# A change to a kernel

A Trainium2 kernel in Tile. Each change is traced through the code before it is run; then its result is given, and at the end why.

## The inputs

From the reference program:

~~~python
D_MODEL = 1024
BATCH = 1
SEQ = 256
DEPTH = 2
CHUNK = 64
N_META = 16
N_A_LAYERS = DEPTH // 2
N_B_LAYERS = DEPTH - N_A_LAYERS
D_RNN = 3 * D_MODEL // 2
N_LRU_BLOCKS = 16
LRU_BLOCK = D_RNN // N_LRU_BLOCKS
LRU_C = 8.0
CONV_A_WIDTH = 4
N_FOX_HEADS = 16
FOX_HEAD_DIM = D_MODEL // N_FOX_HEADS
Q_BLOCK = 128
D_FF = ((8 * D_MODEL // 3 + 255) // 256) * 256
CONV_F_WIDTH = 3
DN_ALPHA = (2 * DEPTH) ** 0.25
DN_BETA = (8 * DEPTH) ** -0.25
LN_EPS = 1e-5
D_FF_2 = 2752
HEAD_DIM = 64
HEAD_SLOTS = 16
NUM_BUCKETS = 32
T5_MAX_EXACT = 16
T5_MAX_DIST = 128
GATHER_Q_BLOCK = 32
RMS_EPS = 1e-6
NEG_INF = -1e30
MLA_HEADS = 8
MLA_NOPE = 64
MLA_ROPE = 32
MLA_V = 64
MLA_Q_LORA = 256
MLA_KV_LORA = 128
ROPE_THETA = 10000.0
NSA_HEADS = 8
NSA_GROUPS = 2
NSA_HPG = NSA_HEADS // NSA_GROUPS
NSA_CMP_LEN = 32
NSA_CMP_STRIDE = 16
NSA_CMP_HID = 256
NSA_SLC_BLOCK = 64
NSA_SLC_TOP = 8
NSA_WINDOW = 512
NSA_FORCED = 1e6
DIL_PAIRS = ((128, 1), (512, 4), (2048, 16))
DIL_HPG = 4
def setup_inputs(seed=0):
    out = dict(first_inputs(seed))
    for name, value in second_inputs(seed + 1).items():
        if name != "x":
            out[name + "_2"] = value
    return out
def setup_inputs(seed=0):
    import zlib
    import numpy as np
    out = dict(_drawn_inputs(seed))
    spreads = {}
    factors = {'a_conv_b': 2.803,
     'a_b_r': 8.0,
     'a_b_i': 8.0,
     'kv_f_b': 3.04,
     'f_conv_b': 6.01,
     'mla_q_norm_g_2': 8.0,
     'mla_kv_norm_g_2': 4.787,
     'mla_qk_g_2': 8.0,
     'nsa_cmp_pe_2': 3.775,
     'nsa_qk_g_2': 8.0,
     'dil_qk_g_2': 8.0,
     'moba_qk_g_2': 8.0}
    for name, (base, spread) in spreads.items():
        noise = np.random.default_rng([zlib.crc32(name.encode()), seed]).standard_normal(out[name].shape)
        drawn = base * np.exp(spread * noise) if base else spread * noise
        out[name] = jnp.asarray(drawn.astype(out[name].dtype))
    for name, factor in factors.items():
        out[name] = (out[name] * factor).astype(out[name].dtype)
    return out
~~~

## The kernel

This version passes the check below. Parts that the changes do not touch are left out, as marked.

~~~python
import math
import concourse.bass as bass
import concourse.tile as tile
from concourse import mybir
F32 = mybir.dt.float32
F32R = mybir.dt.float32r
AF = mybir.ActivationFunctionType
OP = mybir.AluOpType
AX = mybir.AxisListType
PSUM = bass.MemoryType.PSUM
DRAM = bass.MemoryType.DRAM
D = 1024
KC = 8
S = 256
NM = 16
L = S + NM
# ... lines 17 to 21 left out
class Kernel:
    def __init__(self, tc, a, out, dbg=None):
        self.tc, self.nc, self.a, self.out, self.dbg = tc, tc.nc, a, out, dbg
    def tile(self, shape, tag, dt=F32, bufs=None):
        self.n = getattr(self, "n", 0) + 1
        kw = {} if bufs is None else {"bufs": bufs}
        return self.sb.tile(list(shape), dt, tag=tag, name=f"{tag}_{self.n}", **kw)
    def psum(self, tag="s"):
        self.n = getattr(self, "n", 0) + 1
        return self.pp.tile([128, 512], F32, tag=tag, name=f"p{tag}_{self.n}")
# ... lines 32 to 42 left out
        mm(ps, wh, xh, start=start, stop=False)
        mm(ps, wh, xl, start=False, stop=False)
        mm(ps, wl, xh, start=False, stop=stop)
    def raw(self, src, k, w):
        parts = []
        step = min(k, 2048 // w)
        for k0 in range(0, k, step):
# ... lines 50 to 58 left out
            parts.append((k0, kn, t))
        return parts
    def wsplit(self, parts, k, c0, w=128):
# ... lines 62 to 66 left out
    def gemm_in(self, *args, **kw):
        for _ in self.gemm_steps(*args, **kw):
            pass
    def gemm_steps(self, W, cols, xh, xl, n0, n1, epilogue, first=False, tag="g"):
        kmax = W.shape[0] // 128
        for c0, w in cols:
            for m in range(w // 128):
                if m % 2 == 0:
                    b = min(256, w - m * 128)
                    parts = self.raw(W[:, c0 + m * 128 : c0 + m * 128 + b], kmax, b)
                hi, lo = self.wsplit(parts, kmax, (m % 2) * 128)
                if first and m < 4:
                    epilogue(c0 // 128 + m, self.first_tile(hi, lo))
                    yield
# ... lines 81 to 84 left out
                epilogue(c0 // 128 + m, ps)
                yield
    def first_tile(self, hi, lo):
        nc = self.nc
        xh, xl, T, mean, r = self.first
        ps = self.psum("g")[:, : T + 2]
        for k in range(KC):
            self.mm3(ps, hi[:, k, :], lo[:, k, :], xh[:, k, :], xl[:, k, :], k == 0, k == KC - 1)
# ... lines 93 to 99 left out
    def gemm_out(self, W, K, xs, epilogue, load=None, mid=None, before=None):
        nk = -(-K // 128)
        groups = [(k0, min(2, nk - k0)) for k0 in range(0, nk, 2)]
        for half in range(2):
            pss = [self.psum("g") for _ in range(4)]
            rawt = {}
            for k0, kn in groups:
                if k0 % 4 == 0:
# ... lines 108 to 113 left out
                    elif nfull:
                        self.nc.sync.dma_start(
                            t[:, :nfull, :],
                            W[r0 : r0 + nfull * 128, cs].rearrange("(k p) c -> p k c", p=128),
                        )
                    if r0 + nfull * 128 < r1:
                        self.nc.sync.dma_start(t[: r1 - r0 - nfull * 128, nfull, :], W[r0 + nfull * 128 : r1, cs])
# ... lines 121 to 134 left out
                if not last and k0:
                    self.ada(int(K > 2000 and (half, k0) in self.plan["out"]))
# ... lines 137 to 139 left out
                for m in range(4):
# ... lines 141 to 148 left out
                    if last:
                        epilogue(half * 4 + m, pss[m][:, : xh.shape[-1]])
# ... lines 151 to 153 left out
    def stage(self, st, pieces, eng=None):
# ... lines 155 to 165 left out
    def new_x(self, tags=("xh", "xl")):
        self.xh, self.xl = (self.tile([128, KC, L], t, F32R) for t in tags)
    def out_norm(self, W, K, xs, hp, T, gcol, bcol, x0, last=False, early=None, late=None, before=None):
# ... lines 169 to 172 left out
        st = {}
        fh = fl = None
        def open_ahead():
            nonlocal fh, fl
            fh, fl = (self.tile([128, KC, T + 2], t, F32R) for t in early)
# ... lines 178 to 194 left out
        def epi(m, ps):
# ... lines 196 to 226 left out
        self.gemm_out(W, K, xs, epi, mid=mid, before=before)
# ... lines 228 to 240 left out
        for c in range(KC):
            nc.gpsimd.tensor_sub(hp[:, c, :], hp[:, c, :], mb)
        r = self.rsqrt(v, self.eps_ln, 1e-5, T, "m1")
        if early:
            self.first = fh, fl, T, mb, r
# ... lines 246 to 248 left out
        for c0 in range(0, KC, 2):
            for c in (c0, c0 + 1):
                nc.vector.tensor_mul(hp[:, c, :], hp[:, c, :], r)
                g, b = gcol[:, c : c + 1], bcol[:, c : c + 1]
                if last:
                    nc.vector.tensor_scalar(x[:, c, :], hp[:, c, :], g, b, op0=OP.mult, op1=OP.add)
                    self.ahead_x(c)
                    self.squares(c)
# ... lines 257 to 272 left out
    def load_x(self):
        nc, a = self.nc, self.a
        x0 = self.big(0, [128, D])
        x1 = self.big(1, [128, D])
        x2 = self.big(2, [16, D])
# ... lines 278 to 282 left out
        for c in range(KC):
# ... lines 284 to 292 left out
    def busy(self, n):
        ps = self.psum("s")
        for _ in range(n):
            self.nc.tensor.matmul(ps[:, 0:128], self.onesD, self.onesD, start=True, stop=True)
    def recurrent(self):
# ... lines 298 to 347 left out
        def gates(sb):
# ... lines 349 to 355 left out
            for mc_ in range(3):
# ... lines 357 to 365 left out
                for g in range(2):
# ... lines 367 to 371 left out
                    th.append(o)
# ... lines 373 to 392 left out
        W = a["a_w_in"][0]
        blocks = [(0, 128), (128, 128), (256, 256), (512, 512), (1024, 512)]
        self.gemm_in(W, [(DR + c, w) for c, w in blocks], self.xh, self.xl, 0, L, rec_epi)
# ... lines 396 to 400 left out
        after = self.tile([128, 1], "after", bufs=1)
# ... lines 402 to 404 left out
        def gate_epi(m, ps):
            held.append((m, ps))
# ... lines 407 to 422 left out
        self.gemm_in(W, [(0, 512), (512, 256)], self.xh, self.xl, 0, L, gate_epi)
        def before(k0):
            if 2 <= k0 < 8:
                self.gemm_in(W, [(512 + k0 * 128, 256)], self.xh, self.xl, 0, L, gate_epi, tag="s")
# ... lines 427 to 445 left out
    def conv_ffn(self, layer):
# ... lines 447 to 452 left out
        T = L if full else S
# ... lines 454 to 460 left out
        W = a["f_w_in"][layer]
# ... lines 462 to 477 left out
        for c0 in range(0, DF1, 256):
            w = min(256, DF1 - c0)
            pg = self.raw(W[:, c0 : c0 + w], KC, w)
            pv = self.raw(W[:, DF1 + c0 : DF1 + c0 + w], KC, w)
            for j in range(w // 128):
                ys = []
                for parts, m in ((pg, c0 // 128 + j), (pv, 22 + c0 // 128 + j)):
                    hi, lo = self.wsplit(parts, KC, j * 128)
                    if c0 == 0:
                        ps = self.first_tile(hi, lo)
                    else:
                        ps = self.psum("g")[:, :N]
                        for k in range(KC):
                            self.mm3(ps, hi[:, k, :], lo[:, k, :], self.xh[:, k, n0:n1], self.xl[:, k, n0:n1], k == 0, k == KC - 1)
                    ys.append(conv(m, ps))
# ... lines 493 to 497 left out
            self.ada(int(c0 // 256 in self.plan["conv"]))
            if full and c0 // 256 in (0, 3, 6):
                next(bias, None)
# ... lines 501 to 508 left out
    def fox(self):
        nc, a = self.nc, self.a
        W = a["kv_w"]
        kT = self.big(0, [128, 8, L])
        qT = self.big(1, [128, 8, 258])
        V = self.big(2, [128, 2, D])
        VX = self.big(3, [128, 2, D])
# ... lines 516 to 540 left out
        def sg_epi(i, ps):
# ... lines 542 to 545 left out
            gated.append((m, y))
        def gate(n):
            while gated and gated[0][0] < n:
                m, y = gated.pop(0)
                nc.gpsimd.tensor_mul(y, y, O[:, m, :])
                self.split(oh[:, m, :], ol[:, m, :], y)
                last[0] = y
        for g in range(2):
            if g == 0:
                self.gemm_in(W, [(0, 512)], self.xh, self.xl, 0, L, k_epi, True)
# ... lines 556 to 560 left out
                wf = self.tile([128, KC, 16], "wf", bufs=1)
                nc.sync.dma_start(wf, W[:, 2048:2064].rearrange("(k p) c -> p k c", p=128))
# ... lines 563 to 565 left out
                for k in range(KC):
                    nc.tensor.matmul(ps[:16, :L], wf[:, k, :], self.x[:, k, :], start=k == 0, stop=k == KC - 1)
# ... lines 568 to 592 left out
                        nc.vector.tensor_sub(cr[b + 32 : b + 48, o0 : o0 + n], cc[:, :n], cr[b : b + 16, o0 : o0 + n])
                O = self.tile([128, 8, 258], "xh")
                oh = self.tile([128, 8, 258], "xl", F32R)
                ol = self.big(6, [128, 8, 258], F32R)
                pmTs = [self.tile([64, 256], f"m{2 + i}", bufs=1) for i in range(2)]
                for t in pmTs:
                    nc.gpsimd.memset(t, 0.0)
            if g == 0:
                self.gemm_in(Wq, [(0, 512)], self.xh, self.xl, 14, L, q_epi)
            self.gemm_in(W, [(1024 + 512 * g, 512)], self.xh, self.xl, 0, L, v_epi)
            vb(g)
            jobs = []
            for c in range(4 * g, 4 * g + 4):
                jobs += self.fox_pair(c, qT, kT, V, vbd, cr, eh, cmask, pmTs[c % 2], O)
            if g == 0:
                steps = (
# ... lines 609 to 620 stand in the diff
        for _ in sg:
            pass
        gate(8)
        self.warm(last[0])
        hp = self.big(0, [128, 8, 258])
        ln = self.col_ln
        self.out_norm(a["b_w_out"][0], D, lambda k: (oh[:, k, :], ol[:, k, :]), hp, 258, ln[:, 8:16], ln[:, 24:32], 14, early=("B1", "B2"))
    def fox_first(self, qT, kT, vM, cc, selL, maskL, O):
        nc = self.nc
        qb = self.tile([128, 8, 32], "e")
        qf = qb.rearrange("p c j -> p (c j)")
        nc.vector.memset(qb, 0.0)
        nc.vector.tensor_copy(self.diag(qf[0:64], 0), qT[0:64, :, 0:2])
        nc.vector.tensor_copy(self.diag(qf[64:128], 2), qT[64:128, :, 0:2])
        ps = self.psum("s")
        for c in range(KC):
            nc.tensor.matmul(ps[:32, :16], qb[:, c, :], kT[:, c, 0:16], start=c == 0, stop=False)
        nc.tensor.matmul(ps[:32, :16], selL, cc[:, 0:16], start=False, stop=True)
        yield
        pl = self.tile([32, 16], "e")
        st = self.tile([32, 2], "st")
        self.softmax(pl, ps[:32, :16], maskL, st[:, 0:1], st[:, 1:2])
        nc.vector.tensor_scalar_mul(pl, pl, st[:, 1:2])
        yield
# ... lines 645 to 648 left out
        yield
        ps = self.psum("s")
        for c in range(KC):
# ... lines 652 to 654 left out
    def fox_pair(self, c, qT, kT, V, vbd, cr, eh, cmask, pmT, O):
        nc = self.nc
        ctx = {}
        def S(hh):
# ... lines 659 to 667 left out
            st = self.tile([128, 4], "st")
# ... lines 669 to 698 left out
        return [(None, lambda hh=hh: S(hh), lambda hh=hh: F(hh), Vs if hh else None) for hh in range(2)]
# ... lines 700 to 709 left out
    def ada(self, n):
        nc, a = self.nc, self.a
        if n:
            self.ada_late()
        for _ in range(min(n, 72 - self.ada_i)):
            l, b = divmod(self.ada_i // 2, 18)
            k0 = 4 * (self.ada_i % 2)
            self.ada_i += 1
            t = self.tile([128, 4, 512], "raw")
            nc.sync.dma_start(
                t, a["ada_w_2"][l, k0 * 128 : (k0 + 4) * 128, b * 512 : b * 512 + 512].rearrange("(k p) c -> p k c", p=128)
            )
            if k0 == 0:
                self.ada_sum = self.tile([128, 512], "p")
            s = self.ada_sum
            for k in range(4):
                c = self.cact[:, k0 + k : k0 + k + 1]
                if k0 + k == 0:
                    nc.vector.tensor_scalar_mul(s, t[:, 0, :], c)
                else:
                    nc.vector.scalar_tensor_tensor(s, t[:, k, :], c, s, op0=OP.mult, op1=OP.add)
            if k0 == 0:
                continue
            self.late.append((self.ada_i + 1, 18 * l + b, lambda l=l, b=b, s=s: self.ada_sums(l, b, s)))
    def ada_sums(self, l, b, s):
# ... lines 735 to 741 left out
        nc.scalar.activation(e, ps[:, 0:128], AF.Copy, scale=float(D))
        def columns():
            ps = self.psum("s")
            self.transpose(ps[:, 0:128], e)
            nc.vector.tensor_add(
                self.mod[l][:, 4 * b : 4 * b + 4],
# ... lines 748 to 750 left out
        self.late.append((self.ada_i + 1, 18 * l + b, columns))
    def ada_late(self, unit=0):
        while self.late:
            k = next((k for k, (due, u, f) in enumerate(self.late) if u < unit or self.ada_i >= due), None)
# ... lines 755 to 757 left out
    def scales(self, l, n):
        self.ada((l * 3 + n + 1) * 12 - self.ada_i)
        self.ada_late((l * 3 + n + 1) * 6)
        mod = self.mod[l]
        G = self.tile([128, 8], "G")
        g0 = 64 + (l * 3 + n) * 8
        self.nc.vector.scalar_tensor_tensor(
            G, mod[:, n * 24 + 8 : n * 24 + 16], 1.0, self.col_ln[:, g0 : g0 + 8], op0=OP.add, op1=OP.mult
        )
        return G, mod[:, n * 24 : n * 24 + 8]
    def ahead(self, l, f):
# ... lines 769 to 771 left out
        xh, xl = (self.tile([128, KC, S + 2], t, F32R) for t in tags)
        b = sh.unsqueeze(2).to_broadcast([128, KC, 2])
        nc.vector.tensor_copy(xh[:, :, S:], b)
        nc.vector.tensor_sub(xl[:, :, S:], b, xh[:, :, S:])
        self.pre = G, sh, xh, xl, tags
    def ahead_x(self, m):
        G, sh, xh, xl, _ = self.pre
        x = self.X[:, m, :]
        self.nc.scalar.activation(xh[:, m, :S], x, AF.Copy, scale=G[:, m : m + 1])
        self.nc.vector.scalar_tensor_tensor(xl[:, m, :S], x, G[:, m : m + 1], xh[:, m, :S], op0=OP.mult, op1=OP.subtract)
    def modulate(self, G, sh, tags):
        nc = self.nc
        xh, xl = (self.tile([128, KC, S], t, F32R) for t in tags)
        ms = self.psum("s")
        for i, q in enumerate(self.sq):
            nc.tensor.matmul(ms[:, :S], self.onesD, q, start=i == 0, stop=i == len(self.sq) - 1)
        self.sq = []
        r = self.rsqrt(ms[:, :S], self.eps_rms, 1e-6, S, "m4")
        for c0 in range(0, KC, 2):
            t = self.tile([128, 2, S], "p")
            nc.vector.tensor_mul(t, self.X[:, c0 : c0 + 2, :], r.unsqueeze(1).to_broadcast([128, 2, S]))
# ... lines 793 to 800 left out
    def squares(self, m):
        q = self.tile([128, S], "e")
        self.nc.scalar.activation(q, self.X[:, m, :], AF.Square)
        if m == 0 or m > 5:
            self.sq.append(q)
        else:
            self.nc.gpsimd.tensor_add(self.sq[0], self.sq[0], q)
    def residual(self, gate, then):
        nc = self.nc
        if isinstance(then, tuple):
            self.ahead(*then)
        def epi(m, ps):
            x = self.X[:, m, :]
            nc.vector.scalar_tensor_tensor(x, ps, gate[:, m : m + 1], x, op0=OP.mult, op1=OP.add)
            if isinstance(then, tuple):
                self.ahead_x(m)
            if then:
                self.squares(m)
        return epi
    def swiglu(self, l, f):
# ... lines 821 to 824 left out
        nc.vector.tensor_scalar_mul(gate, self.mod[l][:, 48 * f + 16 : 48 * f + 24], 0.5)
        gb = {}
        def gs(k):
            rows = 64 if k == 21 else 128
            if k // 8 not in gb:
                gb[k // 8] = [
                    self.tile([128, 8, S], t, F32R) for t in (("B0", "B3"), ("B1", "B5"), ("B2", tags[1]))[k // 8]
# ... lines 832 to 834 left out
        W = a["ffn_w_in_2"][l, f]
        for c0 in range(0, DF2, 256):
            w = min(256, DF2 - c0)
            pa = self.raw(W[:, c0 : c0 + w], KC, w)
            pb = self.raw(W[:, DF2 + c0 : DF2 + c0 + w], KC, w)
            for j in range(-(-w // 128)):
                jw = min(128, w - j * 128)
                if jw == 128:
                    ops = [self.wsplit(p, KC, j * 128) for p in (pa, pb)]
                else:
                    hi = self.tile([128, KC, 128], "wh", F32R)
                    lo = self.tile([128, KC, 128], "wl", F32R)
# ... lines 847 to 854 left out
                for hi, lo in ops:
                    p = self.psum("g")[:, : xh.shape[-1]]
                    for k in range(KC):
                        self.mm3(p, hi[:, k, :], lo[:, k, :], xh[:, k, :], xl[:, k, :], k == 0, k == KC - 1)
                    ps.append(p)
                y = self.tile([128, S], "e")
                if c0 == 0:
                    v = self.tile([128, S], "e")
                    b = self.tile([128, 2], "ns")
                    for i, u in enumerate((y, v)):
                        nc.vector.tensor_copy(b[:, i : i + 1], ps[i][:, S : S + 1])
                        nc.vector.tensor_mul(u, ps[i][:, :S], r)
                    nc.scalar.activation(y, y, AF.Silu, bias=b[:, 0:1])
                    nc.vector.scalar_tensor_tensor(y, v, b[:, 1:2], y, op0=OP.add, op1=OP.mult)
                    hi, lo = gs(j)
                    self.split(hi, lo, y, lo_eng="pool")
                    continue
                nc.scalar.activation(y[:jw], ps[0][:jw], AF.Silu)
                if jw == 128:
                    nc.vector.tensor_mul(y, y, ps[1])
                else:
                    v = self.tile([128, S], "e")
                    nc.gpsimd.memset(v, 0.0)
                    nc.vector.tensor_copy(v[:jw], ps[0][jw : 2 * jw])
                    nc.vector.tensor_mul(y[:jw], y[:jw], v[:jw])
                hi, lo = gs(c0 // 128 + j)
                self.split(hi, lo, y[:jw], lo_eng="pool")
# ... lines 882 to 888 stand in the diff
        parts = self.raw(W[:, c0 : c0 + w] if len(W.shape) == 2 else W, k_n, w)
        for k0, kn, t in parts:
            for j0 in range(0, kn, step):
                jn = min(step, kn - j0)
                hi = self.tile([128, jn, w], "wh", F32R)
                lo = self.tile([128, jn, w], "wl", F32R)
                self.split(hi, lo, t[:, j0 : j0 + jn, :])
                for tt in range(2):
                    ts_ = slice(tt * 128, tt * 128 + 128)
                    for j in range(jn):
                        k = k0 + j0 + j
                        st, sp = k == 0, k == k_n - 1
# ... lines 901 to 906 stand in the diff
        nc = self.nc
        n = st.shape[-1]
        y = self.tile([128, n], "ns")
        t = self.tile([128, n], "ns")
        nc.scalar.activation(y, st, AF.Abs_reciprocal_sqrt, bias=self.eps_rms, scale=1.0)
        nc.vector.scalar_tensor_tensor(t, st, 1e-6, y, op0=OP.add, op1=OP.mult)
        nc.vector.scalar_tensor_tensor(t, t, -0.5, y, op0=OP.mult, op1=OP.mult)
        nc.vector.scalar_tensor_tensor(st, t, 1.5, y, op0=OP.add, op1=OP.mult)
    def head_ms(self, st, x):
        nc = self.nc
        sq = self.tile([128, x.shape[1], x.shape[2]], "p")
        nc.scalar.activation(sq, x, AF.Square, scale=x.shape[2] ** -0.5)
        nc.vector.tensor_reduce(out=st, in_=sq, op=OP.add, axis=AX.X)
    def pipeline(self, jobs, fill=None):
        n = len(jobs)
        for i in range(-2, n + 3):
# ... lines 923 to 929 stand in the diff
        P = self.tile([128, 384], "p")
        st = self.tile([128, 4], "st")
        for i, (sl, b) in enumerate(((slice(0, 128), b0), (slice(128, 384), b1))):
            mx, rd = st[:, 2 * i : 2 * i + 1], st[:, 2 * i + 1 : 2 * i + 2]
            self.softmax(P[:, sl], ps[:, sl], b, mx, rd)
            if gates is None:
                nc.vector.tensor_scalar_mul(P[:, sl], P[:, sl], rd)
            else:
                nc.vector.tensor_scalar(P[:, sl], P[:, sl], rd, gates[i], op0=OP.mult, op1=OP.mult)
        return P
    def flip_probs(self, P):
        return self.flip3(P[:, 0:128], P[:, 128:256], P[:, 256:384])
    def flip3(self, *srcs):
        ps = self.psum("s")
        for i, s in enumerate(srcs):
# ... lines 945 to 947 left out
        return pt
    def pv(self, ps, V0, V1, pt):
        mm = self.nc.tensor.matmul
        mm(ps[:, 0:128], V0, pt[:, 0:128], start=True, stop=True)
        mm(ps[:, 128:256], V0, pt[:, 128:256], start=True, stop=False)
        mm(ps[:, 128:256], V1, pt[:, 256:384], start=False, stop=True)
    def scores(self, qT, kT):
        ps = self.psum("s")
        mm = self.nc.tensor.matmul
        mm(ps[:, 0:128], qT[:, 0:128], kT[:, 0:128], start=True, stop=True)
        mm(ps[:, 128:384], qT[:, 128:256], kT, start=True, stop=True)
        return ps
    def even_mixer(self, l):
        nc, a = self.nc, self.a
        xh, xl, _ = self.modulate(*self.scales(l, 1), ("xh", "xl"))
# ... lines 963 to 972 stand in the diff
            s = self.tile([128, 3], "st0")
            junk = self.tile([128, 256], "e")
            nc.scalar.activation(junk, z[t][:, 0:256], AF.Square, scale=1.0 / 16, accum_out=s[:, 0:1])
            nc.scalar.activation(junk[:, :128], z[t][:, 256:384], AF.Square, scale=128**-0.5, accum_out=s[:, 1:2])
            nc.scalar.activation(junk[:, :32], z[t][:, 384:416], AF.Square, scale=32**-0.5, accum_out=s[:, 2:3])
            self.rsqrt_narrow(s)
            st.append(s)
        ch, tab = self.mla_low(j, z, st)
        block(928, 512)
        q, kv = self.mla_up(j, ch)
        cmp = self.nsa_compress(j, z)
        block(416, 512)
# ... lines 985 to 1007 stand in the diff
            if k0 < 4:
                nc.sync.dma_start(t, Wo[0:512, cs].rearrange("(k p) c -> p k c", p=128))
# ... lines 1010 to 1016 stand in the diff
        self.split(oh, ol, o, lo_eng="pool")
    def mla_low(self, j, z, st):
        nc, a = self.nc, self.a
        mc = self.col_misc
        rope = self.tile([128, 2, 32], "rope", bufs=1)
        nc.sync.dma_start(rope, a["const_rope"].rearrange("(t p) c -> p t c", p=128))
        gr = self.tile([128, 2, 32], "gr", bufs=1)
        g = a["mla_qk_g_2"][j]
        nc.sync.dma_start(gr, bass.AP(tensor=g.tensor, offset=g.offset + 64, ap=[[0, 128], [96, 2], [1, 32]]))
        tab = self.tile([128, 2, 2, 2, 32], "m5", bufs=1)
        for t in range(2):
            for i in range(2):
                c, s = rope[:, t, 0:16], rope[:, t, 16:32]
                T = tab[:, t, i]
                nc.gpsimd.tensor_mul(T[:, 0, 0:16], c, gr[:, i, 0:16])
# ... lines 1032 to 1051 left out
    def mla_up(self, j, ch):
        nc, a = self.nc, self.a
        q = self.big(3, [128, 2, 768])
        kv = self.big(4, [128, 2, 1024])
        def q_epi(c0, w):
            return lambda t, ps: nc.scalar.copy(q[:, t, c0 : c0 + w], ps)
        def kv_epi(c0, w):
            return lambda t, ps: nc.scalar.copy(kv[:, t, c0 : c0 + w], ps)
        for c0, w in ((0, 512), (512, 256)):
            self.gemm_tm(a["mla_w_uq_2"][j], 2, ch[:, 0:2], ch[:, 3:5], c0, w, q_epi(c0, w))
        for c0, w in ((0, 512), (512, 512)):
            self.gemm_tm(a["mla_w_ukv_2"][j], 1, ch[:, 2:3], ch[:, 5:6], c0, w, kv_epi(c0, w))
        return q, kv
    def mla_norm(self, z, st, q, kv, tab):
        nc = self.nc
        B5 = self.big(5, [128, 2048])
        kf = B5[:, :1536].rearrange("p (t c) -> p t c", t=2)
        for t in range(2):
            q3 = q[:, t, :].rearrange("p (h d) -> p h d", d=96)
            kv3 = kv[:, t, :].rearrange("p (h d) -> p h d", d=128)
            k3 = kf[:, t, :].rearrange("p (h d) -> p h d", d=96)
            s = self.tile([128, 24], "st1")
            self.head_ms(s[:, 0:8], q3[:, :, 0:64])
            self.head_ms(s[:, 8:16], q3[:, :, 64:96])
            self.head_ms(s[:, 16:24], kv3[:, :, 0:64])
            self.rsqrt_narrow(s)
            bc = lambda o, n: s[:, o : o + 8].unsqueeze(2).to_broadcast([128, 8, n])
            nc.vector.tensor_mul(q3[:, :, 0:64], q3[:, :, 0:64], bc(0, 64))
            nc.vector.tensor_mul(k3[:, :, 0:64], kv3[:, :, 0:64], bc(16, 64))
            nc.vector.tensor_mul(q3[:, :, 64:96], q3[:, :, 64:96], bc(8, 32))
            self.rope(q3[:, :, 64:96], q3[:, :, 64:96], tab[:, t, 0], 8)
            kr = self.tile([128, 1, 32], "e")
            nc.vector.tensor_scalar_mul(kr[:, 0, :], z[t][:, 384:416], st[t][:, 2:3])
# ... lines 1085 to 1091 stand in the diff
        nc.sync.dma_start(cm, a["const_causal"])
        jobs = []
        for c in range(4):
            ctx = {}
            def Ts(c=c, ctx=ctx):
                qk = self.tile([96, 2, 2, 256], ("wh", "wl")[c % 2])
                for n, src, perm, gain in (("q", q, self.J, mc[0:96, 9:10]), ("k", kf, self.ident, None)):
                    ps = self.psum("s")
                    for i in range(2):
                        for t in range(2):
                            o = i * 256 + t * 128
                            nc.tensor.transpose(
                                ps[:96, o : o + 128], src[:, t, (2 * c + i) * 96 : (2 * c + i) * 96 + 96], perm
                            )
                    x = qk[:, 0 if n == "q" else 1]
                    xf = x.rearrange("p i n -> p (i n)")
                    if gain is not None:
                        nc.scalar.activation(xf, ps[:96, :], AF.Copy, scale=gain)
                    else:
                        nc.vector.tensor_copy(xf, ps[:96, :])
                    ctx[n] = x
            def Ss(i, c=c, ctx=ctx):
                ps = self.scores(ctx["q"][:, i, :], ctx["k"][:, i, :])
                ctx[i] = self.attn_probs(ps, cm[:, 128:256], cm)
            def Fs(i, c=c, ctx=ctx):
                ctx["pt", i] = self.flip_probs(ctx[i])
            def Vs(c=c, ctx=ctx):
                po = self.psum("s")
# ... lines 1120 to 1126 stand in the diff
    def rope(self, out, x, tab, h):
        nc = self.nc
        t1 = self.tile([128, h, 32], "e")
        t2 = self.tile([128, h, 32], "e")
        b = lambda i, sl: tab[:, i, sl].unsqueeze(1).to_broadcast([128, h, sl.stop - sl.start])
        lo, hi, al = slice(0, 16), slice(16, 32), slice(0, 32)
        nc.vector.tensor_mul(t1, x, b(0, al))
        nc.vector.tensor_mul(t2[:, :, lo], x[:, :, hi], b(1, lo))
        nc.vector.tensor_mul(t2[:, :, hi], x[:, :, lo], b(1, hi))
        nc.vector.tensor_add(out, t1, t2)
    def nsa_compress(self, j, z):
        nc, a = self.nc, self.a
        mc = self.col_misc
        con = self.tile([128, 264], "m2", bufs=1)
        nc.sync.dma_start(con, a["const_nsa"])
# ... lines 1142 to 1145 left out
        for i, zc in enumerate((928, 1056)):
# ... lines 1147 to 1160 left out
            Xcs.append(Xc)
        yield
        ws = []
        for i in range(2):
            for h in range(2):
# ... lines 1166 to 1168 left out
                ws.append(t)
# ... lines 1170 to 1182 left out
        yield
# ... lines 1184 to 1196 left out
        kv = self.tile([32, 2, 64], "e")
        nc.vector.tensor_scalar_mul(kv.rearrange("p i d -> p (i d)"), ps[:32, 0:128], 0.5)
        s = self.tile([128, 1], "st2")
        junk = self.tile([32, 64], "e")
        nc.vector.memset(s, 1.0)
        nc.scalar.activation(junk, kv[:, 0, :], AF.Square, scale=0.125, accum_out=s[:32])
        self.rsqrt_narrow(s)
        yield
        nc.vector.tensor_scalar_mul(kv[:, 0, :], kv[:, 0, :], s[:32])
        bd3 = bd.rearrange("p (g d) -> p g d", g=2)
        kb = self.tile([32, 2, 64], "e")
        nc.vector.tensor_mul(kb, bd3, kv[:, 0:1, :].to_broadcast([32, 2, 64]))
        vb = self.tile([32, 2, 64], "m4", bufs=1)
        nc.vector.tensor_mul(vb, bd3, kv[:, 1:2, :].to_broadcast([32, 2, 64]))
        ps = self.psum("s")
        self.transpose(ps[:, :32], kb.rearrange("p g d -> p (g d)"))
# ... lines 1213 to 1219 stand in the diff
        nc.sync.dma_start(T, self.toeplitz(0, 8))
        B6 = self.big(6, [128, 2048])
        F = B6[:, :1536].rearrange("p (i n) -> p i n", i=6)
        gt = []
        pct = []
        vb = [None]
        def side():
            pk = self.psum("s")
            for t in range(2):
                y = self.tile([128, 512], "p")
                nc.vector.tensor_mul(
                    y.rearrange("p (c g d) -> p g c d", c=4, g=2),
                    z[t][:, 416:928].rearrange("p (g c d) -> p g c d", g=2, c=4),
                    st[t][:, 0:8].rearrange("p (g c) -> p g c", g=2).unsqueeze(3).to_broadcast([128, 2, 4, 64]),
                )
# ... lines 1235 to 1245 left out
            yield
            for t in range(2):
# ... lines 1248 to 1254 left out
                gt.append(g)
            yield
            kcb, vb[0], valid = next(cmp)
            yield
# ... lines 1259 to 1272 left out
            yield
# ... lines 1274 to 1288 left out
            yield
            for c2 in range(2):
# ... lines 1291 to 1296 left out
                pc = (spare, B6[:, 1536:])[c2][:32]
                nc.vector.tensor_copy(pc, ps[:32, :])
                pct.extend([pc[:, 0:256], pc[:, 256:512]])
        jobs = []
        mm = nc.tensor.matmul
        for c in range(4):
            ctx = {}
            for g in range(2):
                for b in range(2):
                    def Ss(c=c, g=g, b=b, ctx=ctx):
                        h = g * 4 + c
                        r = slice(64 * g, 64 * g + 64)
                        ps = self.scores(F[r, c, :], F[r, 4 + b, :])
                        gg = [gt[t][:, h * 3 + 1 + b : h * 3 + 2 + b] for t in range(2)]
                        ctx[g, b] = self.attn_probs(ps, T[:, h, 128:256], T[:, h, :], gg)
                    def Fs(g=g, b=b, ctx=ctx):
                        ctx["pt", g, b] = self.flip_probs(ctx[g, b])
                    def Vs(c=c, g=g, b=b, ctx=ctx):
                        if g == 0 and b == 0:
                            ctx["po"] = self.psum("g")
                        po = ctx["po"]
                        o = po[64 * g : 64 * g + 64, 0:256]
                        pt = ctx["pt", g, b]
                        vs = slice((1312, 1568)[b] + 64 * g, (1312, 1568)[b] + 64 * g + 64)
                        mm(o, z[0][:, vs], pt[:, 0:256], start=b == 0, stop=False)
# ... lines 1322 to 1328 stand in the diff
        nc, a = self.nc, self.a
        xh, xl, _ = self.modulate(*self.scales(l, 1), ("xh", "xl"))
        j = l // 2
        mc = self.col_misc
        v = self.big(0, [128, 2, 1024])
        qT = self.big(3, [128, 8, 256])
        kT = self.big(4, [128, 8, 256])
        T1 = self.big(5, [128, 8, 256])
        T2 = self.big(6, [128, 8, 256])
        O = self.big(1, [128, 4, S])
        nc.sync.dma_start(T1, self.toeplitz(8, 8))
        nc.sync.dma_start(T2[:, 0:4, :], self.toeplitz(16, 4))
        nc.sync.dma_start(T2[:, 4:8, :], self.toeplitz(4, 4))
        W = a["od_w_in_2"][j]
        def norm(x, n):
            s = self.tile([128, 8], "st1")[:, 0:n]
            xx = x.rearrange("p (h d) -> p h d", d=64)
            self.head_ms(s, xx)
            self.rsqrt_narrow(s)
# ... lines 1348 to 1359 left out
        def block(src, done):
            z = [None, None]
            def epi(t, ps):
                z[t] = done(t, ps)
            self.gemm_tm(src, KC, xh, xl, 0, 384, epi)
            return z
# ... lines 1366 to 1376 left out
        def cols(base, pp):
            return W[:, base : base + 768].rearrange("k (g s c) -> k g s c", s=2, c=128)[:, :, pp, :]
        for pp in range(2):
            cs = [pp, 2 + pp, 4 + pp]
            z = block(cols(0, pp), qk(6))
            flips(qT, cs, z, 0, self.J, mc[:, 5:6])
            z = block(cols(768, pp), qk(6))
            flips(kT, cs, z, 0, self.ident, None)
            block(cols(1536, pp), keep(384 * pp))
            self.dilated(pp, qT, kT, v, T1, T2, O)
        z = block(W[:, 2304:2688], qk(6))
# ... lines 1388 to 1395 left out
        z = block(W[:, 2688:3072], last)
        flips(kT, [7], z, 0, self.ident, None)
        o8 = self.tile([128, 8, 256], "xl", F32R)
        for pp in range(2):
            self.split(o8[:, pp, :], o8[:, 4 + pp, :], O[:, pp, :], lo_eng="pool")
        jobs = []
        for pp in range(2):
            ctx = {}
            def Ss(i, pp=pp, ctx=ctx):
                r = slice(64 * i, 64 * i + 64)
                Th = T2[:, 4 + 2 * pp + i, :]
                ps = self.scores(qT[r, 6 + pp, :], kT[r, 6 + pp, :])
                ctx[i] = self.attn_probs(ps, Th[:, 128:256], Th)
            def Fs(i, ctx=ctx):
                ctx["pt", i] = self.flip_probs(ctx[i])
            def Vs(pp=pp, ctx=ctx):
                po = self.psum("s")
                for i in range(2):
                    vs = slice(768 + (2 * pp + i) * 64, 832 + (2 * pp + i) * 64)
                    self.pv(po[64 * i : 64 * i + 64, 0:256], v[:, 0, vs], v[:, 1, vs], ctx["pt", i])
# ... lines 1416 to 1422 stand in the diff
    def dilated(self, pp, qT, kT, v, T1, T2, O):
        nc = self.nc
        pts, Ps = [], []
        for i in range(2):
            r = slice(64 * i, 64 * i + 64)
            s0 = self.psum("s")
            s1 = [self.psum("g"), self.psum("g")]
            P0 = self.tile([128, 3, 128], "p")
            P1 = self.tile([128, 3, 256], "wh")
            st = self.tile([128, 2, 3], "st4")
            for g in range(3):
                c = 2 * g + pp
                h = g * 4 + 2 * pp + i
                Th = T1[:, h, :] if h < 8 else T2[:, h - 8, :]
                a0 = s0[:, g * 128 : g * 128 + 128]
# ... lines 1438 to 1451 left out
            Ps.append((P0, P1))
        for P0, P1 in Ps:
            pts.append([self.flip3(P0[:, g, :], P1[:, g, 0:128], P1[:, g, 128:256]) for g in range(3)])
        po = self.psum("s")
        mm = nc.tensor.matmul
        for i in range(2):
            o = po[64 * i : 64 * i + 64, 0:256]
# ... lines 1459 to 1466 left out
        nc.scalar.copy(O[:, pp, :], po[:, 0:256])
    def t5(self):
# ... lines 1469 to 1474 left out
        oh, e = both[:33], both[64:80]
        nc.sync.dma_start(oh, a["const_t5"].rearrange("p (i c) -> p i c", i=4))
        yield
        for i in range(4):
            ps = self.psum("s")
            nc.tensor.matmul(ps[:16, :384], tab, oh[:, i, :], start=True, stop=True)
            nc.scalar.copy(e[:, i, :], ps[:16, :384])
        yield
# ... lines 1483 to 1497 left out
    def setup(self):
# ... lines 1499 to 1503 left out
        nc.vector.memset(self.onesD, 1.0 / D)
# ... lines 1505 to 1511 left out
        self.x = self.tile([128, KC, L], "x", bufs=1)
# ... lines 1513 to 1517 left out
        st = self.tile([128, 128], "e")
# ... lines 1519 to 1525 left out
    def load_columns2(self):
# ... lines 1527 to 1529 left out
        sa, sb = (self.tile([128, 4, 128], "p") for _ in range(2))
        self.staged = []
        def put(dst, name, pieces):
            self.staged.append((name, dst, self.stage(dst, pieces)))
# ... lines 1534 to 1538 left out
        for l in range(2):
            put((sa, sb)[l][:, 3], f"ada{l}", [r(a["ada_b_2"][l])])
# ... lines 1541 to 1551 left out
        self.staged.append(("misc", misc, 51))
    def finish_columns(self):
# ... lines 1554 to 1557 left out
        self.col_ada = [col[f"ada{l}"] for l in range(2)]
# ... lines 1559 to 1564 left out
        self.mod = [self.tile([128, 72], f"mod{l}", bufs=1) for l in range(2)]
# ... lines 1566 to 1570 left out
    def run(self, upto=99):
        tc, a = self.tc, self.a
        with (
            tc.tile_pool(name="sb", bufs=1) as self.sb,
            tc.tile_pool(name="ps", bufs=1, space=PSUM) as self.pp,
            tc.tile_pool(name="dram", bufs=1, space=DRAM) as self.dp,
        ):
            orig = self.tile
            bufs = {"raw": 5, "wh": 5, "wl": 5, "e": 9, "p": 5, "pt": 3, "st": 8, "G": 4, "ns": 8, "st0": 2, "st1": 4, "st4": 3, "st5": 3}
            pb = {"g": 4, "s": 4}
            def tile_(shape, tag, dt=F32, bufs_=None, **kw):
                b = kw.get("bufs", bufs_)
                if b is None:
                    b = bufs.get(tag, 1)
                return orig(shape, tag, dt, b)
            self.tile = tile_
            self.n = 0
            self.plan = {
# ... lines 1589 to 1597 stand in the diff
                return self.pp.tile([128, 512], F32, tag="p" + tag, name=f"p{tag}_{self.n}", bufs=pb[tag])
            self.psum = psum
            self.setup()
            self.load_x()
            self.load_columns()
            self.recurrent()
            self.dump("h1", self.x)
            if upto <= 1:
                return
            self.conv_ffn(0)
            self.dump("h2", self.x)
            if upto <= 2:
                return
            self.fox()
            self.dump("h3", self.x[:, :, 14:])
            if upto <= 3:
# ... lines 1614 to 1632 left out
def constants():
# ... lines 1634 to 1659 left out
    ang = np.arange(S, dtype=np.float32)[:, None] * inv[None, :]
# ... lines 1661 to 1691 left out
def kernel(**inputs):
# ... lines 1693 to 1698 left out
    args = {
        n[3:]: nc.dram_tensor(n, v.shape, mybir.dt.from_np(v.dtype), kind="ExternalInput").ap() for n, v in arrays.items()
    }
    out = nc.dram_tensor("out_0", (1, S, D), F32, kind="ExternalOutput").ap()
    with tile.TileContext(nc) as tc:
        Kernel(tc, args, out).run()
    r = run_bass_kernel_spmd(nc, [arrays], core_ids=[0])
    return r.results[0]["out_0"]
~~~

## The check

Each version is built for the chip and then run in the instruction-level simulator with its race detector on. The run must end, and the outputs must be finite and agree with the reference within bounds. A version can fail by a data race, a semaphore race, a deadlock, NaN or inf, wrong values, a read of memory that it has not written, or a refusal by the build. The simulator fills memory that was never written with NaN and refuses most reads of bytes that still belong to an earlier tile. Tile gives a tile its slot at its first write; tiles of one tag take their slots in the order in which the code first writes them, while other ready work may be reordered; a deadlock over slots is found when the kernel is built.

## Change 1, to the kernel above

~~~diff
--- before.py
+++ after.py
@@ -609,12 +609,13 @@
                     self.gemm_steps(W, [(512, 512)], self.xh, self.xl, 0, L, k_epi),
                     self.gemm_steps(Wq, [(512, 512)], self.xh, self.xl, 14, L, q_epi),
                 )
-                self.pipeline(jobs, lambda i: next(steps[i // 4], None))
+                self.pipeline(jobs, lambda i: 0 <= i < 8 and next(steps[i // 4], None))
         first = self.fox_first(qT, kT, vM, cc, selL, maskL, O)
         sg = self.gemm_steps(Wq, [(1024, 512), (1536, 512)], self.xh, self.xl, 14, L, sg_epi)
         def fill(i):
-            next(first, None)
-            next(sg, None)
+            if i >= 0:
+                next(first, None)
+                next(sg, None)
             if i > 2:
                 gate(3 + i // 2)
         self.pipeline(jobs, fill)
@@ -882,7 +883,10 @@
             self.ada(int(c0 // 256 in self.plan["swiglu"]))
         self.warm(v)
         self.gemm_out(a["ffn_w_out_2"][l, f], DF2, gs, self.residual(gate, {(0, 0): True, (0, 1): (1, 0), (1, 0): True}.get((l, f))))
-    def gemm_tm(self, W, k_n, xh, xl, c0, w, epilogue):
+    def gemm_tm(self, *args):
+        for _ in self.gemm_tm_steps(*args):
+            pass
+    def gemm_tm_steps(self, W, k_n, xh, xl, c0, w, epilogue):
         nc = self.nc
         ps = [self.psum("g")[:, :w] for _ in range(2)]
         step = 2
@@ -901,6 +905,7 @@
                         nc.tensor.matmul(ps[tt], xh[:, k, ts_], hi[:, j, :], start=st, stop=False)
                         nc.tensor.matmul(ps[tt], xh[:, k, ts_], lo[:, j, :], start=False, stop=False)
                         nc.tensor.matmul(ps[tt], xl[:, k, ts_], hi[:, j, :], start=False, stop=sp)
+                yield
         for tt in range(2):
             epilogue(tt, ps[tt])
     def rsqrt_narrow(self, st):
@@ -923,7 +928,7 @@
             for stage, at in ((0, i + 2), (1, i), (2, i - 2), (3, i - 3)):
                 if 0 <= at < n and jobs[at][stage]:
                     jobs[at][stage]()
-            if fill and 0 <= i < n:
+            if fill:
                 fill(i)
     def attn_probs(self, ps, b0, b1, gates=None):
         nc = self.nc
@@ -963,10 +968,13 @@
         j = l // 2
         W = a["ev_w_in_2"][j]
         z = [self.big(0, [128, 1720]), self.big(1, [128, 1720])]
-        def block(c0, w):
+        def steps(c0, w):
             def epi(t, ps):
                 nc.scalar.copy(z[t][:, c0 : c0 + w], ps)
-            self.gemm_tm(W, KC, xh, xl, c0, w, epi)
+            return self.gemm_tm_steps(W, KC, xh, xl, c0, w, epi)
+        def block(c0, w):
+            for _ in steps(c0, w):
+                pass
         block(0, 416)
         st = []
         for t in range(2):
@@ -985,23 +993,27 @@
         next(cmp)
         kf, spare = self.mla_norm(z, st, q, kv, tab)
         next(cmp)
-        block(1440, 280)
-        next(cmp)
-        oh = self.tile([128, KC, S], "xh", F32R)
-        ol = self.tile([128, KC, S], "xl", F32R)
-        st = []
-        for t in range(2):
-            s = self.tile([128, 12], "st1")
-            self.head_ms(s[:, 0:8], z[t][:, 416:928].rearrange("p (h d) -> p h d", d=64))
-            self.head_ms(s[:, 8:10], z[t][:, 1184:1312].rearrange("p (h d) -> p h d", d=64))
-            self.head_ms(s[:, 10:12], z[t][:, 1440:1568].rearrange("p (h d) -> p h d", d=64))
-            self.rsqrt_narrow(s)
-            st.append(s)
-        side, nsa = self.nsa_jobs(z, st, oh, ol, cmp, spare)
-        mla = self.mla_jobs(q, kf, kv, oh, ol)
+        o, st = [], []
+        def squares():
+            for t in range(2):
+                s = self.tile([128, 12], "st1")
+                self.head_ms(s[:, 0:8], z[t][:, 416:928].rearrange("p (h d) -> p h d", d=64))
+                self.head_ms(s[:, 8:10], z[t][:, 1184:1312].rearrange("p (h d) -> p h d", d=64))
+                self.head_ms(s[:, 10:12], z[t][:, 1440:1568].rearrange("p (h d) -> p h d", d=64))
+                self.rsqrt_narrow(s)
+                st.append(s)
+        side, nsa = self.nsa_jobs(z, st, o, cmp, spare)
+        mla = self.mla_jobs(q, kf, kv, o)
+        rest = steps(1440, 280)
         def fill(i):
-            next(side, None)
-            self.ada(self.plan["even"][i])
+            next(rest, None)
+            if i == 0:
+                next(cmp)
+            if i == 2:
+                squares()
+                o.extend(self.tile([128, KC, S], t, F32R) for t in ("xh", "xl"))
+            if i > 2:
+                next(side, None)
         self.pipeline(mla + nsa, fill)
         Wo = a["ev_w_out_2"][j]
         def rawload(t, k0, nfull, cs):
@@ -1010,7 +1022,7 @@
             else:
                 nc.sync.dma_start(t[0:64], Wo[512:768, cs].rearrange("(k p) c -> p k c", p=64))
                 nc.sync.dma_start(t[64:128], Wo[768:1024, cs].rearrange("(k p) c -> p k c", p=64))
-        self.gemm_out(Wo, D, lambda k: (oh[:, k, :], ol[:, k, :]), self.residual(self.mod[l][:, 40:48], (l, 1)), rawload)
+        self.gemm_out(Wo, D, lambda k: (o[0][:, k, :], o[1][:, k, :]), self.residual(self.mod[l][:, 40:48], (l, 1)), rawload)
     def put_o(self, oh, ol, ps):
         o = self.tile([128, S], "e")
         self.nc.vector.tensor_copy(o, ps)
@@ -1085,7 +1097,7 @@
             self.rope(kr, kr, tab[:, t, 1], 1)
             nc.gpsimd.tensor_copy(k3[:, :, 64:96], kr.to_broadcast([128, 8, 32]))
         return kf, B5[:, 1536:]
-    def mla_jobs(self, q, kf, kv, oh, ol):
+    def mla_jobs(self, q, kf, kv, o2):
         nc, a = self.nc, self.a
         mc = self.col_misc
         cm = self.tile([128, 256], "m1", bufs=1)
@@ -1120,7 +1132,7 @@
                 for i in range(2):
                     v = slice((2 * c + i) * 128 + 64, (2 * c + i) * 128 + 128)
                     self.pv(po[64 * i : 64 * i + 64, 0:256], kv[:, 0, v], kv[:, 1, v], ctx["pt", i])
-                self.put_o(oh[:, c, :], ol[:, c, :], po[:, 0:256])
+                self.put_o(o2[0][:, c, :], o2[1][:, c, :], po[:, 0:256])
             for i in range(2):
                 jobs.append((None if i else Ts, lambda i=i, f=Ss: f(i), lambda i=i, f=Fs: f(i), Vs if i else None))
         return jobs
@@ -1213,7 +1225,7 @@
         kcb = self.tile([128, 32], "kcb")
         nc.vector.tensor_copy(kcb, ps[:, :32])
         yield kcb, vb, valid
-    def nsa_jobs(self, z, st, oh, ol, cmp, spare):
+    def nsa_jobs(self, z, st, o2, cmp, spare):
         nc, a = self.nc, self.a
         mc = self.col_misc
         T = self.big(2, [128, 8, 256])
@@ -1322,7 +1334,7 @@
                         mm(o[:, 128:256], z[1][:, vs], pt[:, 256:384], start=False, stop=False)
                         if g == 1 and b == 1:
                             mm(po[:, 0:256], vb[0].rearrange("p g d -> p (g d)"), pct[c], start=False, stop=True)
-                            self.put_o(oh[:, 4 + c, :], ol[:, 4 + c, :], po[:, 0:256])
+                            self.put_o(o2[0][:, 4 + c, :], o2[1][:, 4 + c, :], po[:, 0:256])
                     jobs.append((None, Ss, Fs, Vs))
         return side(), jobs
     def odd_mixer(self, l):
@@ -1416,7 +1428,7 @@
                 self.put_o(o8[:, 2 + pp, :], o8[:, 6 + pp, :], po[:, 0:256])
             for i in range(2):
                 jobs.append((None, lambda i=i, f=Ss: f(i), lambda i=i, f=Fs: f(i), Vs if i else None))
-        self.pipeline(jobs, lambda i: self.ada(self.plan["moba"][i]))
+        self.pipeline(jobs)
         self.gemm_out(
             a["od_w_out_2"][j], 512, lambda k: (o8[:, k, :], o8[:, 4 + k, :]), self.residual(self.mod[l][:, 40:48], (l, 1))
         )
@@ -1589,9 +1601,6 @@
                 "conv": (3, 5, 7, 9),
                 "swiglu": range(9),
                 "out": ((0, 8), (0, 12), (0, 16), (0, 20), (1, 4), (1, 8), (1, 12), (1, 16)),
-                "fox": [0] * 8,
-                "even": [0] * 24,
-                "moba": [0] * 4,
             }
             def psum(tag="s"):
                 self.n += 1
~~~

### Trace

1. The hunks, in order.
 - fox, `g == 0`: the lambda gains `0 <= i < 8`.
 - fox, second fill: `first` and `sg` advance only for `i >= 0`; `gate(3 + i // 2)` now runs past the last job.
 - `gemm_tm` becomes a wrapper; `gemm_tm_steps` is a generator with a `yield` after each `j0` chunk (PSUM tag "g", tags "wh", "wl", "raw").
 - `pipeline`: `fill(i)` on every trip, i = -2 .. n+2.
 - even_mixer: `steps` added, `block` drains it.
 - even_mixer: `block(1440, 280)`, `next(cmp)`, the statistics and the "xh"/"xl" output tiles move into `fill`.
 - `gemm_out` source, `mla_jobs`, `nsa_jobs` and both `put_o` calls use the lists `o` / `o2`.
 - moba: the fill is dropped.
 - plan: keys "fox", "even", "moba" go.

2. fox first fill. n = 8 jobs there (four pairs, two jobs each). Before, the fill ran for 0..7 and indexed `steps[0]` four times and `steps[1]` four times. With `0 <= i < 8` the same eight calls occur, and i = -2, -1, 8, 9, 10 give False. Without the guard `steps[8 // 4]` would be out of range; the guard closes it.

3. fox second fill. For i in 0..7 nothing changes. New trips are i = 8, 9, 10: `gate(7)`, `gate(7)`, `gate(8)`. Is `O[:, m, :]` complete for those m? Pair c of g = 1 has its last job at index 2(c-4)+1, and stage 3 runs at i = index + 3, so c = 6 finishes at i = 8 and c = 7 at i = 10. In `pipeline` the stages run before `fill(i)`. `gate(7)` at i = 8 takes m up to 6, whose Vs ran that same trip; `gate(8)` at i = 10 takes m = 7 likewise. The trip order closes it. The closing `gate(8)` after `for _ in sg` finds nothing left or the remainder.

4. `gemm_tm` wrapper. Visible callers pass positional arguments: `self.gemm_tm(a["mla_w_uq_2"][j], 2, ch[:, 0:2], ch[:, 3:5], c0, w, q_epi(c0, w))` and `self.gemm_tm(src, KC, xh, xl, 0, 384, epi)`. `*args` carries them, and the loop drains the generator, epilogue included. Drained callers are unchanged.

5. How many `next` calls does `rest = steps(1440, 280)` need? `raw` gets k = 8, w = 280: `step = min(k, 2048 // w)` = min(8, 7) = 7, and `for k0 in range(0, k, step)` gives k0 = 0 and 7. The body that sets `kn` is left out, but two parts covering eight k must be kn = 7 and kn = 1. In `gemm_tm_steps` `step = 2`: for kn = 7, j0 = 0, 2, 4, 6 (jn 2, 2, 2, 1); for kn = 1, j0 = 0. That makes five chunks, hence five yields. The epilogue `epilogue(tt, ps[tt])` stands after both loops, so it is reached on the sixth `next`.

6. When does each `next` occur? `fill` begins with `next(rest, None)` on every trip.
 - i = -2: chunk k 0-1.
 - i = -1: chunk k 2-3.
 - i = 0: chunk k 4-5, then `next(cmp)`.
 - i = 1: chunk k 6.
 - i = 2: chunk k 7, with `sp` true; the generator stops at the fifth yield. Then `squares()` runs.
 - i = 3: sixth call, `nc.scalar.copy(z[t][:, c0 : c0 + w], ps)` for both t.
 
 So `z[t][:, 1440:1720]` is written at i = 3.

7. What does `squares()` read at i = 2? `self.head_ms(s[:, 10:12], z[t][:, 1440:1568].rearrange("p (h d) -> p h d", d=64))`, and `head_ms` starts with `nc.scalar.activation(sq, x, AF.Square, ...)` on those columns. Did another line write them? `z` is `self.big(0, [128, 1720])` and `self.big(1, [128, 1720])`; the blocks filling it are `block(0, 416)`, `block(928, 512)` (928..1439), `block(416, 512)` (416..927) and the 280 columns of `rest`. 416 + 512 + 512 + 280 = 1720: no printed block other than `rest` covers 1440..1719. Before the change `block(1440, 280)` was drained ahead of the statistics; now the read precedes its write in program order. Dependencies are tracked from the order of accesses, so the ScalarE copy at i = 3 is ordered after the read, never before it. Waiting at run time cannot repair this.

8. What do the bytes hold? `z[0]` and `z[1]` have their slots from `block(0, 416)`, so the slots are theirs, but columns 1440..1567 have had no write in these tiles. The big buffers served earlier phases: `big(0)` was `x0` in `load_x`, `kT` and `hp` in fox, and "B0"/"B1" are tags in swiglu. Those bytes thus belong to an earlier tile, or, if never touched, hold the NaN fill. Either way the ScalarE read is of memory this tile never wrote, and the simulator refuses the earlier-tile case. The same holds for t = 0 and t = 1.

9. Could a smaller count of yields save it? If the `yield` were per part, two calls would suffice, but the diff puts it at the level of `for tt in range(2)`, inside `for j0`. The count of five stands.

10. The remaining order. `o.extend(...)` at i = 2 comes after the last matmul on the old `xh`, `xl` (chunk five, same trip). The first `put_o` for MLA is in Vs of job 1, at i = 4, so `o2[0]` exists by then, and the new "xh" tile's first write comes after the old tile's last read. `side` is a generator first advanced at i = 3, after `st` holds two entries and after the epilogue of that trip. These close.

11. PSUM: `rest` holds two of four "g" slots from i = -2 to i = 3; MLA jobs use "s", and `ctx["po"] = self.psum("g")` belongs to NSA jobs, index 8 and later, at i = 11. No pressure. For "wh"/"wl", five slots each; `qk` of c = 0 and c = 2 take "wh", and the chunk tiles die after their matmuls.

12. `nsa_jobs` now issues its `T` load into `big(2)` before the moved `next(cmp)`. Would the third stretch of `cmp` still read a tile in that slot? Those lines of `nsa_compress` are left out, so nothing is claimed.

13. Plan and moba. The removed lists were all zeros, and `ada(0)` loops over `min(0, ...)`, doing nothing. `self.pipeline(jobs)` leaves `fill` None, and `if fill:` skips it. Closed.

14. Weighing. One fault is certain on every schedule: `squares()` reads columns 1440..1567 of `z` one trip before the epilogue of `rest` writes them. Nothing in the printed lines stops the build earlier, apart from the unseen slot question of step 12. The first symptom forecast is a refused read of bytes not written by this tile; if it were let through, NaN or wrong key norms would come next.

Verdict before the run: it reads memory that it has not written, or goes out of bounds (chance of passing: 3 in 100).

### Result

The version read memory that it had not written, or went out of bounds.

~~~text
RuntimeError: Attempt to read data for sbuf tensor B0_1629_11527 (id: 1248) accessed memory that's potentially conflicting with
  - B0_1324_9256 (line 28, 
~~~

## Trying a fix

Steps 6 and 7 found it. The refused tile B0_1629_11527 is likely z[0], and B0_1324_9256 the earlier user of those bytes; the message is cut after "line 28,". The repair must put `squares()` behind the sixth `next(rest, None)`, which occurs at i = 3.

~~~diff
--- before.py
+++ after.py
@@ -1010,5 +1010,5 @@
             if i == 0:
                 next(cmp)
-            if i == 2:
+            if i == 3:
                 squares()
                 o.extend(self.tile([128, KC, S], t, F32R) for t in ("xh", "xl"))
~~~

At i = 3 the first line of `fill` runs both epilogue copies, then `squares()` reads 1440..1567, then `side` starts with two entries in `st`. The list `o` is filled in that trip too, one trip before the first `put_o` at i = 4. The slots of tag "p" now see the statistics and the first stretch of `side` in one trip, but those tiles die quickly. A fault in the left-out stretches of `cmp` or `side` remains the main risk. Chance of passing: 87 in 100.

The patched version passed the check.

The run confirms that reading the statistics one trip later is enough in the simulator; the patched version was not run on a chip. The patch cures the fault and adds no wait beyond the needed one. The overlap of `rest` with the jobs stays; the statistics and the creation of the `o` tiles move from i = 2 to i = 3. Draining `rest` at i = 2 before `squares()` would be another place to mend.

## Why change 1 failed

The rule comes from the code: a generator's tail after its last `yield` runs only on one further `next`. The refusal is the checker's. Before the change, `block(1440, 280)` was drained, tail included, ahead of the statistics, and that protected these lines.

A chip would be harmed too (not run): Tile keeps the later copy behind the earlier read, so the statistics for these columns would come from stale bytes.

The trace in hindsight. The forecast before the first run was right, and steps 5 to 7 decided it. Recounted: 2048 // 280 = 7, chunks 4 + 1, and `gate` reaching 7, 7, 8 at i = 8, 9, 10, with pair 6 done at 8 and pair 7 at 10. One side remark is false: step 9 says that with a `yield` per part two calls would suffice. The two parts would give two yields, and the epilogue after the loops would need a third call. With five calls made by i = 2, that placement would have let the epilogue run before `squares()`. The code has the `yield` per chunk, so the forecast does not rest on this.

Step 8 left open whether the bytes belonged to an earlier tile or were NaN fill; the message settles the former for the B0 tile that it names; it says nothing of `z[1]`. Step 5 took `kn` from left-out lines, and the results agree with it. Step 12 left open the early load of `T` into `big(2)`; the patched version keeps that order and passed the simulator.

To carry over. When a drained helper becomes a generator advanced once per trip, count its yields and find which `next` runs the code after the last one, then compare that trip with the first reader of its output.
